# A change to a kernel

A Trainium2 kernel in raw Bass. Each change is traced through the code before it is run; then its result is given, and at the end why.

## The inputs

From the reference program:

~~~python
D_MODEL = 1024
BATCH = 1
SEQ = 256
DEPTH = 1
HEAD_DIM = 64
RWKV_HEADS = 6
RWKV_W = RWKV_HEADS * HEAD_DIM
D_DECAY_LORA = 64
D_AAA_LORA = 64
D_GATE_LORA = 128
RWKV_SPLITS = (RWKV_W, RWKV_W, RWKV_W, D_DECAY_LORA, D_AAA_LORA, D_GATE_LORA)
RWKV_COLS = sum(RWKV_SPLITS)
GN_EPS = 64e-5
NSA_Q_HEADS = 6
NSA_KV_GROUPS = 2
NSA_Q_PER_KV = NSA_Q_HEADS // NSA_KV_GROUPS
NSA_W = NSA_Q_HEADS * HEAD_DIM
NSA_KV_W = NSA_KV_GROUPS * HEAD_DIM
NSA_N_BRANCH = 3
NSA_SPLITS = (NSA_W,) + (NSA_KV_W,) * 6 + (NSA_Q_HEADS * NSA_N_BRANCH,)
NSA_COLS = sum(NSA_SPLITS)
CMP_LEN = 32
CMP_STRIDE = 16
CMP_HIDDEN = 128
SEL_LEN = 64
SEL_TOPK = 16
WINDOW = 512
Q_BLOCK = 64
FORCED_BONUS = 1e3
NEG_INF = -1e30
S5_GROUPS = 16
S5_CH = 16
S5_W = S5_GROUPS * S5_CH
S5_STATE = 64
DT_MIN = 0.001
DT_MAX = 0.1
D_MIX = RWKV_W + NSA_W + S5_W
N_IN = RWKV_COLS + NSA_COLS + S5_W
D_FF = 2816
CONV_W = 3
PLE_DIM = 256
NORM_EPS = 1e-6
DEPTH_2 = 2
N_POOL_LAYERS = DEPTH_2 // 2
ATTN_BLOCK = 128
def setup_inputs(seed=0):
    out = dict(first_inputs(seed))
    for name, value in second_inputs(seed + 1).items():
        if name != "x":
            out[name + "_2"] = value
    return out
def setup_inputs(seed=0):
    import zlib
    import numpy as np
    out = dict(_drawn_inputs(seed))
    spreads = {}
    factors = {'post_mix_norm': 3.738,
     'pre_ffn_norm': 3.498,
     'post_ffn_norm': 4.765,
     'rw_k_k': 7.73,
     'rw_k_a': 4.228,
     'rw_gn_w': 4.828,
     'rw_gn_b': 4.522,
     'cmp_pe_k': 64.0,
     'cmp_pe_v': 8.0,
     's5_lam_re': 64.0,
     's5_lam_im': 25.6,
     's5_log_dt': 26.544,
     's5_b_re': 36.896,
     's5_b_im': 35.752,
     's5_c_re': 36.808,
     's5_c_im': 36.28,
     'conv_b': 3.578,
     'ple_norm': 8.0,
     'ada_b_2': 3.27,
     'norm1_g_2': 7.089,
     'norm2_g_2': 4.892,
     'pool_scale_2': 3.654,
     'kv_norm_g_2': 8.0,
     'kv_ada_b_2': 8.0,
     'ffn_conv_b_2': 8.0}
    for name, (base, spread) in spreads.items():
        noise = np.random.default_rng([zlib.crc32(name.encode()), seed]).standard_normal(out[name].shape)
        drawn = base * np.exp(spread * noise) if base else spread * noise
        out[name] = __import__('jax').numpy.asarray(drawn.astype(out[name].dtype))
    for name, factor in factors.items():
        out[name] = (out[name] * factor).astype(out[name].dtype)
    return out
~~~

## The kernel

This version passes the check below. Parts that the changes do not touch are left out, as marked.

~~~python
import itertools
import math
from contextlib import ExitStack
import concourse.bass as bass
from concourse import mybir
F32 = mybir.dt.float32
F32R = mybir.dt.float32r
ALU = mybir.AluOpType
ACT = mybir.ActivationFunctionType
AX = mybir.AxisListType
P = 128
T = 256
D = 1024
KT = D // P
FF = 2816
FT = FF // P
HD = 64
BANKS = 8
SLOTS = 6
SLOT = 2048
# ... lines 21 to 45 left out
    def emit(self, ins, signal=None, value=None):
        signal = signal or self.own
        ins.then_inc(signal, 1)
        self.count[signal.name] = value or self.count.get(signal.name, 0) + 1
        self.open[signal.name] = (signal, self.count[signal.name])
    def settle(self):
        for signal, value in self.open.values():
            self.eng.wait_ge(signal, value)
        self.open = {}
def two_block_kernel(nc, a, out):
    ctx = ExitStack()
    with ctx:
        sems = {}
        def sem(name):
            if name not in sems:
                sems[name] = ctx.enter_context(nc.semaphore(name))
            return sems[name]
        def sb(name, cols, rows=P):
            return ctx.enter_context(nc.sbuf_tensor(name, [rows, cols], F32))
        def shaped(flat, *dims):
            names = "abcdef"[:len(dims)]
            return flat.rearrange(f"p ({' '.join(names)}) -> p {' '.join(names)}", **dict(zip(names, dims)))
        ident = sb("ident", P)
        steady = ctx.enter_context(nc.sbuf_tensor("steady", [P, P], F32R))
        ones_mean = sb("ones_mean", P)
        head_ones = sb("head_ones", P)
        head_mean = sb("head_mean", P)
        head_center = sb("head_center", P)
        masks = shaped(sb("masks", 6 * P), 6, P)
        U8, L8M, L16M, L32M, U32S, U32I = (masks[:, i, :] for i in range(6))
        scan_keep = sb("scan_keep", T)
        dist = shaped(sb("dist", 2 * T), 2, T)
        late = sb("late", 11 * T)
# ... lines 79 to 85 left out
        cdist = shaped(sb("cdist", 30), 2, NCMP)
        cbias = shaped(sb("cbias", 180), 2, 6, NCMP)
        block3 = sb("block3", 3)
        block2 = sb("block2", 2)
        row_ok = sb("row_ok", 2)
        par = sb("par", 6 * P + 8)
        dt_rows = sb("dt_rows", 2)
# ... lines 93 to 98 stand in the diff
        gsc = sb("gsc", 40)
        pT = shaped(sb("pT", 2 * T), 2, T)
        h = shaped(sb("h", KT * T), KT, T)
        rs = sb("rs", 16)
        gn_small = shaped(sb("gn_small", 24), 2, 3, 2, 2)
        HN, ARENA0, ARENA = SLOTS * SLOT, SLOTS * SLOT + 2 * KT * T, 27520
        def place(name, off, dtype, *dims):
            with ExitStack() as brief:
                if off:
                    brief.enter_context(nc.sbuf_tensor(name + "_offset", [P, off], F32))
                flat = brief.enter_context(nc.sbuf_tensor(name, [P, math.prod(dims)], dtype))
            return shaped(flat, *dims)
        ring = place("ring", 0, F32, SLOTS, SLOT)
        ring_lo = place("ring_lo", 0, F32R, SLOTS, SLOT)
        hn = place("hn", HN, F32, KT, T)
        hn_lo = place("hn_lo", HN, F32R, KT, T)
        hn_hi = place("hn_hi", HN + KT * T, F32R, KT, T)
        hn_pair = place("hn_pair", HN, F32R, KT, 2, T)
        up_lo, up_hi = hn_pair[:, :, 0, :], hn_pair[:, :, 1, :]
        h_last = place("h_last", HN + KT * T, F32, KT, T)
        arena = place("arena", ARENA0, F32, 1, ARENA)[:, 0, :]
        def at(off, *dims):
            n = math.prod(dims)
            assert off + n <= ARENA, (off, dims)
            flat = arena[:, off:off + n]
            return flat if len(dims) == 1 else shaped(flat, *dims)
        def parts(name, off, *dims):
            assert off + math.prod(dims) <= ARENA
            return place(name, ARENA0 + off, F32R, *dims)
# ... lines 128 to 141 left out
        M0 = 7680
        tabC, tabS = at(M0, 8, T), at(M0 + 2048, 8, T)
        BT = at(M0 + 4096, 2, 2, P)
        CT = at(M0 + 4608, 2, 2, P)
        wglu = at(M0 + 5120, 2, 512)
        s5w = at(M0 + 6144, 2, 5, 2, T)
        s5v = at(M0 + 11264, 24, 8)
        bfull = at(M0 + 11456, 2, 8, 16)
        bmul = at(M0 + 11712, 2, 8, 16)
        bdup = at(M0 + 11968, 2, 8, 2, 16)
        cdup = at(M0 + 12480, 2, 2, P)
        ygel = at(M0 + 12992, 2, T)
        s5g = at(M0 + 13504, 2, T)
        powr = at(M0 + 14016, 2, 8)
        ptmp = at(M0 + 14032, 2, 8, P)
        assert M0 + 16080 <= ARENA
        nsc = at(M0 + 17664, 2, 2, T)
        gate_rows = ygel[0:18, 0, :]
        npt = at(M0 + 18688, 2, 4, P)
        NB = M0 + 15312
        otok = at(M0 + 14480, 2, 384)
        chid = at(NB, P)
        hid = at(NB + 768, 2, 32)
        kcT = at(NB + 896, 2, NCMP)
        vbd = at(NB + 928, 2, 3, HD)
        csc = at(NB + 1312, 2, 6, 32)
        cst = at(NB + 1696, 2, 4, 6)
        nst = at(NB + 1744, 4, 4, 2)
# ... lines 170 to 180 stand in the diff
        EB, HB = at(M0, 4, 3, P), at(M0 + 1536, 4, 3, P)
        ST = at(2816, 7, 3, P)
        Pend = at(5632, 3, 8)
        assert M0 + 17664 <= ARENA
        HI0 = ARENA - HI_SLOTS * SLOT
# ... lines 186 to 190 left out
        early_pair = parts("early_hi", M0 + 6144, 2, SLOT)
        early_hi = [early_pair[:, 0, :], early_pair[:, 1, :], parts("early_third", M0 + 17664, 1, SLOT)[:, 0, :]]
# ... lines 193 to 375 left out
        def freed(job):
            return given_back(job) or (bank_free[bank_no[job]], free_rank[job])
# ... lines 378 to 394 left out
        setup_in, small_in = sem("setup_in"), sem("small_in")
        block = ctx.enter_context(nc.Block())
        INV = [("L2", 0, 1, None, 4), ("N2", 1, 0, None, 5), ("L4", 5, 4, None, 6), ("Y1", 4, 7, 7, 8),
               ("T8", 6, 8, 8, 0), ("T8t", 0, None, None, 1), ("Ya", 2, 0, None, 4), ("T16", 1, 4, 0, 5),
# ... lines 399 to 406 stand in the diff
            current = [None]
            ada_left = list(EARLY_ADA)
            ada_open, held = [False], set()
            last_in, ranks, turn_of = {}, [0] * BANKS, [0]
# ... lines 411 to 428 left out
            def opened(job):
                bank = next_bank()
                numbered(job, bank)
                return banks[:, bank, :]
            def held_back():
                bank = next_bank()
                held.add(bank)
# ... lines 436 to 447 left out
            def chunk(key):
                if key not in begun:
                    in_turn(key)
                    begun.add(key)
# ... lines 452 to 466 left out
            def copied(job):
                pe.wait_ge(*freed(job))
            def mm(o, l, r, start=True, stop=True, **k):
                return nc.tensor.matmul(o, l, r, start=start, stop=stop, **k)
            def close(ins, jobs=1):
                ins.then_inc(psum_ready, jobs)
            def turn(job, pieces):
                b, off = opened(job), 0
                for src in pieces:
                    n, m = src.shape[0], src.shape[1]
                    last = nc.tensor.transpose(b[0:m, off:off + n], src, ident[0:n, 0:n])
# ... lines 478 to 709 left out
            def compressed_hidden():
# ... lines 711 to 714 left out
                for lp in range(16):
                    for x in (0, 1):
                        for i in range(4):
                            v, g = i // 2, i % 2
                            pos = col("pe_v" if v else "pe_k", lp).broadcast_to([P, NCMP])
                            last = mm(b[32 * i:32 * i + NCMP, 0:P], pos if x else kcs[:, 2 * v + g, 2 * lp:2 * lp + 225:16],
                                      w1[v][:, lp, :], start=(lp == x == 0), stop=(lp == 15 and x == 1),
                                      tile_position=(0, 32 * i))
# ... lines 723 to 738 left out
            def compressed_scores():
# ... lines 740 to 742 left out
                for s in range(2):
                    halves = [opened(("cs", s, x)) for x in range(2)]
# ... lines 745 to 776 left out
            def compressed_values():
# ... lines 778 to 780 left out
                copied(("vc",))
                for s in range(2):
                    copied(("ct", s))
# ... lines 784 to 796 left out
            for j in range(8):
# ... lines 798 to 801 left out
                elif j == 1:
                    copied(("cmq",))
# ... lines 804 to 806 left out
                elif j == 3:
                    compressed_scores()
                    for i in range(2):
                        copied(("kd", i))
# ... lines 811 to 818 left out
            for i in range(3, 12):
# ... lines 820 to 838 left out
                elif i == 8:
                    pe.wait_ge(sem("kk_sq"), 1)
                    for c in range(3):
                        b = opened(("kks", c))
                        close(mm(b[:, 0:T], head_ones[:, :], W[5][:, c, :]))
                elif i == 10:
                    pe.wait_ge(sem("bonus_in"), 1)
                    for c in range(3):
                        b = opened(("bon", c))
                        close(mm(b[:, 0:T], head_ones[:, :], W[5][:, c, :]))
            nsa_values(11)
            ada()
            pe.wait_ge(sem("otok_ready"), 1)
# ... lines 852 to 858 stand in the diff
                    for b, q in halves:
                        last = mm(b[:, c * P:c * P + P], W[lw][q, c, cut], W[rw][q, c, cut])
                close(last, 2)
            def tokens_out(s, xs):
# ... lines 863 to 885 stand in the diff
                for x in range(4):
                    copied(("tk", s, x))
                b = opened(("mv", s))
                for c in range(3):
                    for p in range(2):
                        o = c * P + p * HD
                        last = mm(b[:, o:o + HD], KEEP[s][0][:, p, c, :], tok4[s][:, 3, c, p * HD:p * HD + HD])
                close(last)
# ... lines 894 to 903 stand in the diff
                    copied(("au", s, p))
                quarters = [(r, slice(32 * r, 32 * r + 32)) for r in range(4) if 4 * s + r < 7]
                heads = [(opened(("H", s, r)), q) for r, q in quarters]
                for c in range(3):
# ... lines 908 to 917 left out
            def receptance(s):
                for p in range(2):
                    copied(("Rb", s, p))
                b = opened(("rt", s))
                for c in range(3):
                    for p in range(2):
                        last = mm(b[64 * p:64 * p + 64, c * P:c * P + P], AU[s][:, c, 0, p * HD:p * HD + HD],
                                  KEEP[s][1][:, p, c, :])
                close(last)
            def state(q):
                s, r = q // 4, q % 4
                copied(("E", s, r))
                copied(("H", 0, 0) if q == 1 else ("st", q - 1))
# ... lines 931 to 935 left out
            def outputs(s):
                for p in range(2):
                    copied(("Rk", s, p))
                b = opened(("ol", s))
                for c in range(3):
                    for p in range(2):
                        last = mm(b[64 * p:64 * p + 64, c * P:c * P + P], AU[s][:, c, 1, p * HD:p * HD + HD],
                                  KEEP[s][1][:, p, c, :], start=(c == 0), stop=False, skip_group_check=True)
                for c in range(3):
                    for p in range(2):
                        last = mm(b[64 * p:64 * p + 64, c * P:c * P + P], tok4[s][:, 3, c, p * HD:p * HD + HD],
                                  KEEP[s][2][:, p, c, :], start=False, stop=False, skip_group_check=True)
                copied(("st", 3 if s == 0 else 6))
                copied(("rt", s))
                for q in range(max(1, 4 * s), 4 * s + 4):
                    for c in range(3):
                        o = c * P + 32 * (q % 4)
                        last = mm(b[:, o:o + 32], ST[:, q - 1, c, :], W[9][:, c, 32 * q:32 * q + 32],
# ... lines 954 to 966 stand in the diff
                    tokens_out(0, (0, 1))
                elif name == "Ya":
                    tokens_out(0, (2, 3))
                elif name == "Yb":
                    gram("MT", 0)
                elif name in ("T8", "T16"):
                    ada()
            gram("Rb", 0)
            gram("Rk", 0)
# ... lines 976 to 984 left out
            gram("MT", 1)
            gram("Rb", 1)
            state(3)
            gram("Rk", 1)
# ... lines 989 to 997 left out
            for s in range(2):
                copied(("ol", s))
# ... lines 1000 to 1015 left out
            for i in range(2):
                copied(("glu", i))
            for c in range(3):
                copied(("oT", c))
            pe.wait_ge(sem("gn_rec"), 1)
            for c, b in enumerate(gw_banks):
                for s in range(2):
                    for p in range(2):
                        last = mm(b[p * HD:p * HD + HD, s * P:s * P + P],
                                  gn_small[:, 1, c, s, p:p + 1].broadcast_to([P, HD]), ident[:, :])
                close(last)
            def spread_kept(i):
# ... lines 1028 to 1032 left out
                for s in range(2):
                    last = mm(banks[:, kept[3], s * P:s * P + P], rs_of(i)[:, 2 + s:3 + s].broadcast_to([P, P]), ident[:, :])
# ... lines 1035 to 1045 left out
            def ffn(f, first, ms):
# ... lines 1047 to 1062 left out
                for m in range(4):
# ... lines 1064 to 1079 left out
                    for c in range(3):
# ... lines 1081 to 1083 left out
                        for i in range(2):
# ... lines 1085 to 1087 left out
                            cut = slice(i * P, i * P + P)
# ... lines 1089 to 1282 left out
            def out_passes(m, bank, ks):
                w = chunk(("do", m // 2))
                cut = slice(128 * (m % 2), 128 * (m % 2) + 128)
# ... lines 1286 to 1326 left out
            def take(job):
                eng.wait_ge(psum_ready, job_no[job] + 1)
                return bank_of(job)
# ... lines 1330 to 1339 left out
        def small_inputs(eng):
# ... lines 1341 to 1347 left out
            for ri, nm in enumerate(("s5_b_re", "s5_b_im")):
                eng.dma_start(bfull[:, ri], a[nm][0].rearrange("(j g) n c -> (g n) j c", g=2)).then_inc(small_in, 16)
            for ri, nm in enumerate(("s5_c_re", "s5_c_im")):
# ... lines 1351 to 1354 left out
        def _(sp):
            sp.dma_start(xtok, a["x"][0].rearrange("(s p) d -> p s d", p=P)).then_inc(setup_in, 16)
            order = sorted(chunk_no, key=chunk_no.get)
            for n, key in enumerate(order):
# ... lines 1359 to 1379 left out
        def _(pool):
            led = Ledger(pool, sem("pool_own"))
# ... lines 1382 to 1392 left out
            led.emit(g.memset(ident[:, :], 0.0), sem("ident_ready"))
            led.emit(g.memset(steady[:, :].bitcast(F32), 1.0), sem("steady_ready"))
            keep_if(ident[:, :], ALU.not_equal, 0, 1, [[-1, P]], 1.0, sem("ident_ready"))
# ... lines 1396 to 1398 left out
            led.emit(g.memset(masks[:, :, :], 1.0))
# ... lines 1400 to 1410 left out
            for m, size in ((U8, 8), (L8M, 8), (L16M, 16), (L32M, 32), (U32S, 32), (U32I, 32)):
# ... lines 1412 to 1414 left out
            led.emit(g.tensor_tensor(low, raw, high.bitcast(F32), ALU.subtract), sem("first_lo"))
            for m, up, strict in ((U8, 1, 1), (L8M, 0, 1), (L16M, 0, 1), (L32M, 0, 1), (U32S, 1, 1), (U32I, 1, 0)):
                keep_if(m, ALU.is_ge, -strict, -1 if up else 1, [[1 if up else -1, P]])
            led.settle()
# ... lines 1419 to 1424 stand in the diff
                            allow_small_or_imprecise_dtypes=True))
            led.emit(g.iota(cdist[:, :, :], pattern=[[P, 2], [-16, NCMP]], base=-31, channel_multiplier=1,
                            allow_small_or_imprecise_dtypes=True))
            keep_if(dist[:, :, :], ALU.is_ge, 0, 1, [[P, 2], [-1, T]], FAR)
# ... lines 1429 to 1433 left out
            for hh, sl in enumerate(nsa_slopes(6)):
# ... lines 1435 to 1444 left out
            while n < T:
                led.settle()
                pc, ps = (powr[:, x, :].unsqueeze(2).broadcast_to([P, 8, n]) for x in range(2))
                lo, hi = slice(0, n), slice(n, 2 * n)
                for tab, (x, y), op in ((tabC, (tabC, tabS), ALU.subtract), (tabS, (tabS, tabC), ALU.add)):
# ... lines 1450 to 1466 left out
            def turned_in(j):
                w = s5w[:, j % 2]
                pool.wait_ge(*freed(("bu", j)))
                led.emit(g.tensor_tensor(w[:, 2, 0, :], w[:, 0, 0, :], w[:, 1, 1, :], ALU.add))
                led.emit(g.tensor_tensor(w[:, 2, 1, :], w[:, 0, 1, :], w[:, 1, 0, :], ALU.subtract), sem("s5_in"))
            turned_in(0)
            for j in range(8):
# ... lines 1474 to 1480 left out
                led.emit(g.tensor_tensor(w[:, 4, 1, :], w[:, 0, 1, :], w[:, 1, 0, :], ALU.add), sem("s5_states"))
# ... lines 1482 to 1493 left out
            for gq in range(4):
                for o in (0, BAND0):
                    led.emit(g.tensor_tensor(bands[:, gq, o:o + P], bands[:, gq, o:o + P], ident[:, :], ALU.subtract),
# ... lines 1497 to 1541 left out
        def _(dve):
# ... lines 1543 to 1563 left out
            def take(job):
                modulation_before(job)
                return take0(job)
# ... lines 1567 to 1569 left out
            def tt(o, x, y, op, signal=None, value=None):
                led.emit(v.tensor_tensor(o, x, y, op), signal, value)
# ... lines 1572 to 1576 left out
            def copy(o, x, signal=None, value=None):
                led.emit(v.tensor_copy(o, x), signal, value)
# ... lines 1579 to 1655 left out
            copy(shaped(dt_wide[0:8, :], 2, HD), dt_rows[0:8, :].unsqueeze(2).broadcast_to([8, 2, HD]), sem("dt_spread"))
# ... lines 1657 to 1752 left out
            def s5_scan(j, between=None):
# ... lines 1754 to 1762 left out
                tt(w[:, 1], w[:, 3], tabS[:, j, :].unsqueeze(1).broadcast_to([P, 2, T]), MUL, sem("s5_out"))
# ... lines 1764 to 1813 left out
            for j in range(8):
# ... lines 1815 to 1828 left out
                elif j == 4:
# ... lines 1830 to 1839 left out
                    for s in range(2):
                        tt(csc[:, s, :, 0:NCMP], csc[:, s, :, 0:NCMP], cst[:, s, 3, :].unsqueeze(2).broadcast_to([P, 6, NCMP]),
                           MUL, sem("cmp_probs"))
                elif j > 4:
                    if j == 5:
                        for s in range(2):
                            b = take(("cpv", s))
                            copy(otok[:, s, :], b[:, 0:384], *freed(("cpv", s)))
                    nsa_round(j - 5)
            s5_y(6)
            for i in range(3, 12):
# ... lines 1851 to 1861 left out
                elif i == 6:
# ... lines 1863 to 1866 left out
                    ts(W[0], W[0], -0.5 * math.exp(-0.5), MUL, -0.5 * math.exp(-0.5), ADD)
                    settle()
                    for c in range(3):
                        led.emit(v.tensor_tensor_scan(W[1][:, c, :], scan_keep[:, :], W[0][:, c, :], 0.0, MUL, ADD))
                    settle()
                    tt(W[0], W[1], W[0], SUB, sem("logs"))
                    for c in range(3):
                        ts(W[4][:, c, :], kk_[:, c, :], col("k_k", c), MUL)
                    settle()
                    tt(W[5], W[4], W[4], MUL, sem("kk_sq"))
                elif i == 7:
                    for c in range(3):
                        placed(("ap", c))
                    ts(W[3], W[3], 0.5, MUL, 0.5, ADD)
                    settle()
                    for c in range(3):
                        ts(W[11][:, c, :], W[3][:, c, :], col("k_a", c), MUL, omka(c), ADD)
                    settle()
                    tt(kk_, kk_, W[11], MUL)
                elif i == 8:
                    for c in range(3):
                        b = take(("kks", c))
                        ts(W[5][:, c, :], b[:, 0:T], 1e-24, ALU.max, signal=freed(("kks", c))[0], value=freed(("kks", c))[1])
                    settle()
                    rec(W[5], W[5], sem("kk_rec"))
                elif i == 9:
                    dve.wait_ge(sem("exps"), 3)
                    tt(W[8], kk_, W[2], MUL)
                    tt(W[9], rr, W[1], MUL)
                    copy(Pend[:, :, :], W[1][:, :, 31::32])
                    dve.wait_ge(sem("kk_root"), 1)
                    tt(W[4], W[4], W[5], MUL)
                    settle()
                    for c in range(3):
                        stt(W[5][:, c, :], rr[:, c, :], col("r_k", c), kk_[:, c, :], MUL, MUL,
                            sem("bonus_in") if c == 2 else None)
                    tt(W[7], W[4], W[3], MUL)
                    stt(W[6].rearrange("p a b -> p (a b)"), W[4].rearrange("p a b -> p (a b)"), -1.0,
                        W[0].rearrange("p a b -> p (a b)"), MUL, MUL)
                    settle()
                    tt(W[7], W[7], W[2], MUL, sem("gram_in"))
                elif i == 10:
                    for c in range(3):
                        b = take(("bon", c))
                        tt(W[11][:, c, :], b[:, 0:T], vv[:, c, :], MUL, *freed(("bon", c)))
            nsa_out(11)
            settle()
            led.emit(v.memset(nst[:, 0, 0, :], 0.0), sem("otok_ready"))
            def over3(m):
# ... lines 1916 to 1954 stand in the diff
            def masked_values(s):
                b = take(("mv", s))
                copy(AM[s][:, :, 1, :], three(b), *freed(("mv", s)))
            def solved(s):
                b = take(("au", s, 0))
                copy(AU[s][:, :, :, 0:HD], shaped(b[:, 0:384], 3, 2, HD), *freed(("au", s, 0)))
            def block(q):
                s, r = q // 4, q % 4
                b = three(take(("H", s, r)))
# ... lines 1964 to 1967 left out
                if q:
                    b = three(take(("E", s, r)))
                    tt(b, b, over3(head_ones[:, :]), MUL)
                    settle()
                    tt(EB[:, r], b, over3(ident[:, :]), ADD, *freed(("E", s, r)))
            def receptance(s):
                b = take(("rt", s))
                cut = slice(s * P, s * P + P)
                tt(W[9][:, :, cut], three(b), W[9][:, :, cut], ADD, *freed(("rt", s)))
                settle()
            def state(q):
                b = three(take(("st", q)))
# ... lines 1980 to 1991 left out
            masked((("MT", 0, U32S), ("Rb", 1, U32I), ("Rk", 2, U32I)), 1)
# ... lines 1993 to 2011 left out
            for c in range(3):
                stt(gw[c], gw[c], col("gn_b", c), W[11][:, c, :], ADD, ADD)
            settle()
            for c in range(3):
                tt(gw[c], gw[c], W[10][:, c, :], MUL, sem("mix_rw"))
# ... lines 2017 to 2201 left out
            def dil_bias(i):
# ... lines 2203 to 2206 left out
                for x in range(2):
                    b = take(("da", i, x))
                    for br in range(3):
                        cut = slice(nk + HD * (br - 1), nk + HD * br) if br else slice(0, nk)
                        stt(dsc[s][:, x, cut], far_dist[:, br - 1, s, :] if br else near_dist[:, s, 0:nk],
                            -float(slopes48[16 * br + 2 * hp + x]), b[:, cut], MUL, ADD,
# ... lines 2213 to 2219 left out
            def dil_out(i):
# ... lines 2221 to 2223 left out
                copy(y, shaped(b[:, P:2 * P], 4, 32))
# ... lines 2225 to 2258 left out
        def _(act_):
# ... lines 2260 to 2263 left out
            def af(o, x, func=ACT.Identity, signal=None, value=None, **k):
                led.emit(nc.scalar.activation(o, x, func, **k), signal, value)
            def sums_before(job):
                while sum_jobs and job_no[sum_jobs[0]] < job_no[job]:
                    aj = sum_jobs.pop(0)
                    af(late_sums if aj[1] else sums, take0(aj), ACT.Identity, *freed(aj))
# ... lines 2270 to 2272 left out
            def reach(job, limit=99):
                sums_before(job)
                while high_done[0] < len(split_order) and limit:
# ... lines 2276 to 2279 left out
                    earlier = before + chunk_order[max(0, chunk_no[key] - SLOTS):max(0, chunk_no[key] - SLOTS + 1)]
                    home_free = ("au", 1, 1) if n < 2 else ("ol", 1)
                    if any(used_at[x] >= job_no[job] for x in earlier) or job_no[job] <= job_no[home_free]:
                        break
# ... lines 2284 to 2291 stand in the diff
                    raw, _, high = chunk_flat(key)
                    af(high, raw, ACT.Identity, sem("hi_ready"))
                    high_done[0] += 1
            def take(job):
                reach(job)
                return take0(job)
# ... lines 2298 to 2300 left out
            def high_part(x_hi, x, **k):
                af(x_hi, x, ACT.Identity, sem("x_high"), **k)
# ... lines 2303 to 2309 left out
            def summed_squares(i, dst_, after):
                sqrt_table()
                for k in range(KT):
                    after(k)
                    o = dst_[:, k, :] if k else take0(("acc", i))[:, 0:T]
# ... lines 2315 to 2318 left out
            def high_parts(i, n, high, bias=lambda k: None, slots=None):
                x = slots or norm_slots(i)
                for k in range(KT):
                    act_.wait_ge(sem("x_scaled"), KT * n + k + 1)
                    high_part(high[:, k, :], x[k % len(x)], **({} if bias(k) is None else {"bias": bias(k)}))
# ... lines 2324 to 2330 left out
            af(h[:, 6:8, :], shaped(b, 2, T), ACT.Identity, *freed(("xT", 3)))
            def early_high(c):
# ... lines 2333 to 2336 left out
                af(high, raw, ACT.Identity, sem("early_hi"))
# ... lines 2338 to 2350 left out
            def rw(i):
                b = take(("rw", i))
                af(zs[:, i, :], b[:, 0:T], ACT.Identity, sem("shift_own"), scale=omm(i))
            def q_(i):
                b = take(("q", i))
                af(qT[:, i, :], b[:, 0:T], ACT.Identity, *freed(("q", i)), scale=0.125)
            def vtok_(s):
                b = take(("vtok", s))
                af(vtok[:, s, :], b[:, 0:T], ACT.Identity, *freed(("vtok", s)))
            def kc_(i):
                b = take(("kc", i))
                for g in range(2):
                    group = b[64 * g:64 * g + 64, :]
                    af(kcs[0:64, 2 * i + g, :], group[:, 0:T])
                    af(kcs[64:128, 2 * i + g, 0:T - 1], group[:, 1:T], ACT.Identity,
# ... lines 2366 to 2386 left out
            act_.wait_ge(*freed(("rw", 9)))
            af(zs[0:64, 9, :], zs[0:64, 9, :], ACT.Tanh, sem("lora_tanh"))
            act_.wait_ge(*freed(("rw", 10)))
# ... lines 2390 to 2392 left out
            for i in range(4):
                q = slice(32 * i, 32 * i + NCMP)
                af(chid[q, :], b[q, 0:P], ACT.Identity, *(freed(("cmq",)) if i == 3 else (None, None)))
            b = shaped(take(("cmph",))[:, 0:P], 4, 32)[:, :, 0:NCMP]
            af(hid[:, 0:2, 0:NCMP], b[:, 0:2, :], ACT.Gelu_apprx_tanh)
            af(hidv[:, :, :, 0:NCMP], b[:, 2:4, :].unsqueeze(2).broadcast_to([P, 2, 3, NCMP]), ACT.Gelu_apprx_tanh,
               *freed(("cmph",)))
            b = take(("kcT",))
            af(kcT[:, :, :], shaped(b[:, 0:30], 2, NCMP), ACT.Identity, *freed(("kcT",)))
# ... lines 2402 to 2413 left out
            def nsa_copy(i):
# ... lines 2415 to 2418 left out
                af(npt[:, u].rearrange("p (a b) c -> p a b c", a=2)[:, :, 0:s + 1, :],
                   shaped(b, 2, 2, P)[:, :, 0:s + 1, :], ACT.Identity, *freed(("np", i)))
            nsa_exp(0)
            for i in range(12):
# ... lines 2423 to 2435 left out
                elif i == 6:
                    for c in range(3):
                        b = take(("wp", c))
                        af(W[0][:, c, :], b[:, 0:T], ACT.Tanh, *freed(("wp", c)), scale=0.5, bias=hw0(c))
                elif i == 7:
                    for c in range(3):
                        b = take(("ap", c))
                        af(W[3][:, c, :], b[:, 0:T], ACT.Tanh, *freed(("ap", c)), scale=0.5, bias=ha0(c))
                    for c in range(3):
                        b = take(("gp", c))
                        af(W[10][:, c, :], b[:, 0:T], ACT.Identity, *freed(("gp", c)))
                    reach(("gp", 2))
                    act_.wait_ge(sem("logs"), 1)
                    af(W[2], W[1], ACT.Exp, sem("exps"), scale=-1.0)
                    af(W[0], W[0], ACT.Exp, sem("exps"))
                    af(W[1], W[1], ACT.Exp, sem("exps"))
                elif i == 8:
                    reach(("kks", 2))
                    act_.wait_ge(sem("kk_rec"), 1)
                    af(W[5], W[5], ACT.Sqrt, sem("kk_root"))
            for c in range(3):
                b = take(("oT", c))
                high_part(hn_hi[:, 3 + c, :], b[:, 0:T])
                af(hn[:, 3 + c, :], b[:, 0:T], ACT.Identity, *freed(("oT", c)))
# ... lines 2460 to 2480 stand in the diff
                b = take(("au", s, 1))
                af(AU[s][:, :, :, HD:P], shaped(b[:, 0:384], 3, 2, HD), ACT.Identity, *freed(("au", s, 1)))
            def outputs(s):
                b = take(("ol", s))
                af(zs[:, 0:3, s * P:s * P + P], shaped(b[:, 0:384], 3, P), ACT.Identity, *freed(("ol", s)))
# ... lines 2486 to 2491 left out
            def ple(m):
                b = take0(("pl", m))
                af(eb[:, m, :], b[:, 0:T], ACT.Identity, *freed(("pl", m)))
            for c in range(3):
                af(zs[:, 3 + c, :], take0(("gm", c))[:, 0:T], ACT.Square, sem("gn_sq"))
            for c in range(3):
                af(zs[:, c, :], bank_of(("gm", c))[:, 0:T], ACT.Identity, *freed(("gm", c)))
# ... lines 2499 to 2507 left out
            def out_squares(i, jobs, y, k0=0):
                sqrt_table()
                for k, job in enumerate(jobs, k0):
# ... lines 2511 to 2513 left out
                    af(y[:, k, :], b[:, 0:T], ACT.Identity, *freed(job))
            def modulate(i, n, high, sh, slots=None):
                high_parts(i, n, high, lambda k: mod[:, sh + k:sh + k + 1], slots)
            def ffn(f):
# ... lines 2518 to 2520 left out
                def own(x, j):
# ... lines 2522 to 2533 left out
                    af(ct[:, j % 2, x, :], b[:, 0:T], ACT.Identity, sem("conv_own"), scale=par[:, w:w + 1],
# ... lines 2535 to 2545 left out
                def half_copy(x, j):
# ... lines 2547 to 2549 left out
                    af(ct[:, j % 2, 1, :], b[:, 0:T], ACT.Identity, sem("half_copied"))
# ... lines 2551 to 2574 left out
            for k in range(KT):
# ... lines 2576 to 2580 left out
                af(h[:, k, :], x[k % 3], ACT.Identity, sem("h_copied"))
# ... lines 2582 to 2595 left out
            for k in range(KT):
                act_.wait_ge(sem("h_ready"), 8 + k + 1)
                high_part(hn_hi[:, k, :], x[k % 3])
                af(h[:, k, :], x[k % 3], ACT.Identity, sem("h_copied"))
# ... lines 2600 to 2619 left out
            def pooled(m):
                b = take(("pp", m))
                high_part(eT_hi[:, m, :], b[:, 0:T], scale=col("pool_scale", m))
                af(b[:, T:2 * T], b[:, 0:T], ACT.Identity, sem("pp_scaled"), scale=col("pool_scale", m))
# ... lines 2624 to 2732 left out
            for k in range(KT):
# ... lines 2734 to 2736 left out
                af(h_last[:, k, :], h[:, k, :], ACT.Identity, sem("h_gained"), scale=col("final", k))
# ... lines 2738 to 2764 left out
~~~

## The check

Each version is built for the chip and then run in the instruction-level simulator with its race detector on. The run must end, and the outputs must be finite and agree with the reference within bounds. A version can fail by a data race, a semaphore race, a deadlock, NaN or inf, wrong values, a read of memory that it has not written, or a refusal by the build. The simulator fills memory that was never written with NaN and refuses most reads of bytes that still belong to an earlier tile.

## Change 1, to the kernel above

~~~diff
--- before.py
+++ after.py
@@ -93,6 +93,7 @@
         dt_wide = sb("dt_wide", P)
         drv = sb("drv", 32)
         cond = sb("cond", KT)
+        chunk_ident = sb("chunk_ident", 32)
         first_gain = sb("first_gain", KT)
         gain_rows = sb("gain_rows", P, KT)
         mod = sb("mod", 112)
@@ -170,11 +171,9 @@
         cpt = (at(M0 + 14032, 2, P), at(NB + P, 2, P))
         hidv = at(M0 + 14288, 2, 3, 32)
         W = [at(M0 + 768 * i, 3, T) for i in range(12)]
-        TM = [[at(M0 + 768 * i, 2, 3, P) for i in range(6)] + [at(M0 + 15360 + 768 * i, 2, 3, P) for i in range(3)],
-              [at(o, 2, 3, P) for o in (2816, 3584, 4352, 5664, 6432, M0 + 17664, M0 + 18432)] +
-              [place("hn_a", HN, F32, 2, 3, P), place("hn_b", HN + KT * T, F32, 2, 3, P)]]
-        KEEP = [[at(M0 + 12288 + 768 * i, 2, 3, P) for i in range(4)],
-                [TM[0][4], TM[0][5], TM[1][7], at(768, 2, 3, P)]]
+        CHUNKS = [at(M0 + 384 * i, 2, 6, 32) for i in range(9)] + [at(M0 + 14592, 2, 6, 32)]
+        KEEP = [[at(M0 + 12288 + 768 * i, 2, 3, P) for i in range(3)],
+                [at(M0 + 3072, 2, 3, P), at(M0 + 3840, 2, 3, P), place("hn_a", HN, F32, 2, 3, P)]]
         tok4 = [at(M0 + 9216, 4, 3, P), at(5664, 4, 3, P)]
         AM = [at(M0 + 10752, 3, 2, P), place("am_1", HN + KT * T, F32, 3, 2, P)]
         AU = [at(M0 + 11520, 3, 2, P), at(1536, 3, 2, P)]
@@ -399,8 +398,7 @@
                ("T16t", 5, None, None, 6), ("Yb", 3, 5, None, 7), ("T32", 6, 7, 5, 9)]
         INV_NEEDS = {"L2": (), "N2": (), "L4": ("L2", "N2"), "Y1": ("L2",), "T8": ("L4", "Y1"), "T8t": ("T8",),
                      "Ya": ("T8",), "T16": ("T8t", "Ya"), "T16t": ("T16",), "Yb": ("T16",), "T32": ("T16t", "Yb")}
-        def tmat(s, i):
-            return KEEP[s][3] if i == 9 else TM[s][i]
+        ON_SCALAR = ("L2", "L4", "T8t", "T16t")
         @block.tensor
         def _(pe):
             landed_count = [0] * SLOTS
@@ -852,7 +850,7 @@
             for c in range(3):
                 turn(("oT", c), [otok[:, s, c * P:c * P + P] for s in range(2)])
             def gram(name, s):
-                lw, rw = {"N": (7, 6), "L": (6, 7), "MT": (8, 6), "Rb": (7, 9), "Rk": (8, 9)}[name]
+                lw, rw = {"MT": (8, 6), "Rb": (7, 9), "Rk": (8, 9)}[name]
                 cut = slice(s * P, s * P + P)
                 halves = [(opened((name, s, p)), slice(64 * p, 64 * p + 64)) for p in range(2)]
                 for c in range(3):
@@ -863,23 +861,34 @@
                 for x in xs:
                     src = (W[6], W[7], W[8], zs[:, 6:9, :])[x]
                     turn(("tk", s, x), [src[:, c, s * P:s * P + P] for c in range(3)])
+            def chunk_grams():
+                halves = [(opened(("NL", p)), slice(64 * p, 64 * p + 64)) for p in range(2)]
+                for x, (lw, rw) in enumerate(((7, 6), (6, 7))):
+                    for s in range(2):
+                        for c in range(3):
+                            o = 192 * x + 32 * (3 * s + c)
+                            for r in range(4):
+                                cut = slice(s * P + 32 * r, s * P + 32 * r + 32)
+                                for p, (b, q) in enumerate(halves):
+                                    last = mm(b[32 * r:32 * r + 32, o:o + 32], W[lw][q, c, cut], W[rw][q, c, cut],
+                                              tile_position=(64 * p, 32 * r))
+                close(last, 2)
             def inverse_step(name, lw, rw):
-                for s in range(2):
-                    if name == "Y1":
-                        pe.wait_ge(sem("tri_ready"), s + 1)
-                    for p in range(2):
-                        if name in ("Ya", "Yb"):
-                            pe.wait_ge(sem("tri_low"), 4)
-                        for needed in INV_NEEDS[name]:
-                            copied((needed, s, p))
-                        b = opened((name, s, p))
-                        for c in range(3):
-                            o = b[:, c * P:c * P + P]
-                            if rw is None:
-                                last = nc.tensor.transpose(o, tmat(s, lw)[:, p, c, :], ident[:, :])
-                            else:
-                                last = mm(o, tmat(s, lw)[:, p, c, :], tmat(s, rw)[:, p, c, :])
-                        close(last)
+                if name == "Y1":
+                    pe.wait_ge(sem("tri_ready"), 1)
+                if name in ("Ya", "Yb"):
+                    pe.wait_ge(sem("tri_low"), 1)
+                for needed in INV_NEEDS[name]:
+                    copied(("inv", needed))
+                b = opened(("inv", name))
+                for p in range(2):
+                    for m in range(6):
+                        o = 192 * p + 32 * m
+                        for r in range(4):
+                            q = slice(32 * r, 32 * r + 32)
+                            right = chunk_ident[q, :] if rw is None else CHUNKS[rw][q, p, m, :]
+                            last = mm(b[q, o:o + 32], CHUNKS[lw][q, p, m, :], right, tile_position=(32 * r, 32 * r))
+                close(last)
             def masked_values(s):
                 for p in range(2):
                     copied(("MT", s, p))
@@ -894,10 +903,13 @@
             def solved(s):
                 copied(("mv", s))
                 for p in range(2):
-                    copied(("T32", s, p))
+                    copied(("inv", "T32"))
                     b = opened(("au", s, p))
                     for c in range(3):
-                        last = mm(b[:, c * P:c * P + P], KEEP[s][3][:, p, c, :], AM[s][:, c, :, p * HD:p * HD + HD])
+                        for r in range(4):
+                            q = slice(32 * r, 32 * r + 32)
+                            last = mm(b[q, c * P:c * P + P], CHUNKS[9][q, p, 3 * s + c, :],
+                                      AM[s][q, c, :, p * HD:p * HD + HD], tile_position=(32 * r, 32 * r))
                     close(last)
             def blocks(s):
                 for p in range(2):
@@ -954,13 +966,8 @@
                                   start=False, stop=(q == 4 * s + 3), skip_group_check=True)
                 close(last)
             pe.wait_ge(sem("gram_in"), 1)
-            for s in range(2):
-                gram("N", s)
-                gram("L", s)
+            chunk_grams()
             pe.wait_ge(sem("tri_first"), 4)
-            for s in range(2):
-                for p in range(2):
-                    copied(("N", s, p))
             for name, lw, rw, _add, _dst in INV:
                 inverse_step(name, lw, rw)
                 if name == "Y1":
@@ -1419,6 +1426,14 @@
             led.emit(g.tensor_tensor(L32M, L32M, L16M, ALU.subtract))
             led.settle()
             led.emit(g.tensor_tensor(L16M, L16M, L8M, ALU.subtract))
+            for r in range(4):
+                q = slice(32 * r, 32 * r + 32)
+                led.settle()
+                led.emit(g.tensor_copy(chunk_ident[q, :], ident[q, q]))
+            for r in range(1, 4):
+                q = slice(32 * r, 32 * r + 32)
+                led.settle()
+                led.emit(g.tensor_copy(masks[q, 0:4, 0:32], masks[q, 0:4, q]))
             keep_if(row_ok[:, :], ALU.is_ge, -31, 1, [[P, 2]])
             led.emit(g.memset(shaped(scan_keep[:, :], 8, 32)[:, :, 0], 0.0))
             led.emit(g.iota(dist[:, :, :], pattern=[[P, 2], [-1, T]], base=0, channel_multiplier=1,
@@ -1916,39 +1931,34 @@
                 return m.unsqueeze(1).broadcast_to([P, 3, P])
             def three(b):
                 return shaped(b[:, 0:384], 3, P)
-            for s in range(2):
-                for p in range(2):
-                    b = take(("N", s, p))
-                    tt(TM[s][0][:, p], three(b), over3(U8), MUL, *freed(("N", s, p)))
-                for p in range(2):
-                    b = take(("L", s, p))
-                    tt(TM[s][1][:, p], three(b), over3(L8M), MUL, sem("tri_first"))
-            settle()
-            for s in range(2):
-                for p in range(2):
-                    tt(TM[s][7][:, p], TM[s][0][:, p], over3(ident[:, :]), ADD, sem("tri_ready") if p else None)
+            def each(m, n):
+                return m[:, 0:32].unsqueeze(1).broadcast_to([P, n, 32])
+            def both(x):
+                return x.rearrange("p a b c -> p (a b) c")
+            for p in range(2):
+                b = take(("NL", p))
+                tt(CHUNKS[0][:, p], shaped(b[:, 0:192], 6, 32), each(U8, 6), MUL, sem("tri_first"))
+                tt(CHUNKS[1][:, p], shaped(b[:, 192:384], 6, 32), each(L8M, 6), MUL, sem("tri_first"))
+            settle()
+            tt(both(CHUNKS[7]), both(CHUNKS[0]), each(chunk_ident, 12), ADD, sem("tri_ready"))
             def masked(names, s):
                 for name, k, m in names:
                     for p in range(2):
                         b = take((name, s, p))
                         tt(KEEP[s][k][:, p], three(b), over3(m), MUL, *freed((name, s, p)))
             for name, _l, _r, add, to in INV:
-                for s in range(2):
-                    for p in range(1 if add is None else 2):
-                        b = take((name, s, p))
-                        if add is None:
-                            copy(tmat(s, to)[:, p], three(b), *freed((name, s, p)))
-                        else:
-                            tt(tmat(s, to)[:, p], three(b), tmat(s, add)[:, p], ADD, *freed((name, s, p)))
+                if name not in ON_SCALAR:
+                    b = shaped(take(("inv", name))[:, 0:384], 12, 32)
+                    if add is None:
+                        copy(both(CHUNKS[to]), b, *freed(("inv", name)))
+                    else:
+                        tt(both(CHUNKS[to]), b, both(CHUNKS[add]), ADD, *freed(("inv", name)))
                 if name == "N2":
-                    for s in range(2):
-                        for p in range(2):
-                            dve.wait_ge(*freed(("L", s, p)))
-                            tt(TM[s][2][:, p], TM[s][3][:, p], over3(L16M), MUL)
+                    for p in range(2):
+                        dve.wait_ge(*freed(("NL", p)))
+                    tt(both(CHUNKS[2]), both(CHUNKS[3]), each(L16M, 12), MUL)
                     settle()
-                    for s in range(2):
-                        for p in range(2):
-                            tt(TM[s][3][:, p], TM[s][3][:, p], over3(L32M), MUL, sem("tri_low"))
+                    tt(both(CHUNKS[3]), both(CHUNKS[3]), each(L32M, 12), MUL, sem("tri_low"))
             masked((("MT", 0, U32S), ("Rb", 1, U32I), ("Rk", 2, U32I)), 0)
             for k in range(3, 8):
                 low_part(k - 3, hn_lo[:, k, :], hn[:, k, :], hn_hi[:, k, :])
@@ -2284,8 +2294,7 @@
                     if n in (0, 2):
                         act_.wait_ge(psum_ready, job_no[home_free] + 1)
                     if n < 2:
-                        act_.wait_ge(*freed(("T32", 1, 0)))
-                        act_.wait_ge(*freed(("T32", 1, 1)))
+                        act_.wait_ge(*freed(("inv", "T32")))
                     for x in before:
                         act_.wait_ge(*chunk_used[x])
                     act_.wait_ge(*chunk_landed[key])
@@ -2460,21 +2469,19 @@
             for m in range(2):
                 gone(("glu", m))
                 high_part(hn_hi[:, 6 + m, :], hn[:, 6 + m, :])
-            for s in range(2):
-                for p in range(2):
-                    act_.wait_ge(sem("tri_first"), 2 * s + p + 1)
-                    b = take(("L", s, p))
-                    af(TM[s][3][:, p], shaped(b[:, 0:384], 3, P), ACT.Identity, *freed(("L", s, p)))
+            for p in range(2):
+                act_.wait_ge(sem("tri_first"), 2 * p + 2)
+                b = take(("NL", p))
+                af(CHUNKS[3][:, p], shaped(b[:, 192:384], 6, 32), ACT.Identity, *freed(("NL", p)))
             def tokens_out(s, xs):
                 for x in xs:
                     b = take(("tk", s, x))
                     o = AM[s][:, :, 0, :] if x == 0 else tok4[s][:, x]
                     af(o, shaped(b[:, 0:384], 3, P), ACT.Identity, *freed(("tk", s, x)))
             for name, _l, _r, add, dst_ in INV:
-                if add is None:
-                    for s in range(2):
-                        b = take((name, s, 1))
-                        af(tmat(s, dst_)[:, 1], shaped(b[:, 0:384], 3, P), ACT.Identity, *freed((name, s, 1)))
+                if name in ON_SCALAR:
+                    b = take(("inv", name))
+                    af(CHUNKS[dst_].rearrange("p a b c -> p (a b c)"), b[:, 0:384], ACT.Identity, *freed(("inv", name)))
                 if name in ("Y1", "Ya"):
                     tokens_out(0, (0, 1) if name == "Y1" else (2, 3))
             def solved(s):
~~~

### Trace

1. Hunks in order.
 - New SBUF tensor `chunk_ident` [128,32].
 - `TM` goes. `CHUNKS` are ten [128,2,6,32] arena views. `KEEP` loses its fourth entries.
 - `tmat` goes. `ON_SCALAR` names L2, L4, T8t, T16t.
 - PE: `gram` loses N and L. `chunk_grams` opens two banks ("NL",p). `inverse_step` uses one bank per step and 32x32 tiles. `solved` uses 32-row tiles.
 - Pool: copies into `chunk_ident` and `masks[q,0:4,0:32]`.
 - DVE: 32-wide masks, and only the non-scalar steps. ACT: the "NL" copy and the `ON_SCALAR` steps. The wait in `reach` becomes ("inv","T32").

2. Space. `chunk_ident` adds 128 bytes per partition. Placed region: 12288 + 4096 + 27520 = 43904 columns. Visible tensors: 768 (ident, steady, four squares) + 768 + 256 + 512 + 2816 + 210 + 7 + 776 + 2 + 128 + 32 + 8 + 8 + 128 + 112 + 40 + 512 + 2048 + 16 + 24 = 9171, and 9203 with the new one. That is 53107 columns, 212428 bytes, against about 208 KiB usable. The margin is a few hundred bytes, less whatever lines 79-85 allocate. Those are left out; they may be only views of `late`. This remains a risk, not a finding.

3. Arena overlap. `CHUNKS[0..8]` cover M0 to M0+3456, inside W[0] to W[4]. `CHUNKS[9]` is M0+14592 to M0+14976, after `KEEP[0][2]`, which ends at M0+14592. Are W[0..4] still live? Their last readers are DVE operations before `sem("gram_in")` (W[4] and W[0] in the `W[6]` stt, W[3] and W[2] in the `W[7]` operations). `settle()` precedes the final `W[7]` write, and PE waits on gram_in before the NL job that DVE takes. W[6] starts at M0+4608, untouched. `KEEP[1][0]` at M0+3072 overlaps `CHUNKS[8]`, whose readers are the T8 matmul and the T8 addition. DVE writes `KEEP[1][0]` only in `masked(...,1)`, after T32. `otok`, at M0+14480 to 15248, overlaps `CHUNKS[9]`. Its oT transposes precede T32 on PE, and DVE writes slot 9 after `take(("inv","T32"))`.

4. `chunk_grams` geometry. For x=0, s=0, c=0, r=0, p=0, the operands are W[7][0:64,0,0:32] and W[6] likewise, with output b[0:32,0:32] at tile (0,0). For x=1, s=1, c=2, r=3, p=1, the operand start is 64, the token cut is 224:256, the output is rows 96:128, columns 352:384, tile (64,96). Row start and column start match the operands. The two row tiles p use different banks. Every matmul starts and stops alone at its own columns, so clearing `has_written` loses no sum. `close(last, 2)` follows both opens; the Trainium skill's TensorE page gives in-order matmul completion, so the last one covers both banks.

5. Do the diagonal blocks suffice? U8, L8M, L16M and L32M all keep pairs within one 32-token block, hence the former products are block diagonal too. Columns are m = 3s+c. `inverse_step` writes 192p+32m, and `both(...)` gives index 6p+m, equal to 12 blocks of 32. `solved` reads `[q, p, 3*s+c, :]`, K=32, M=32, with right side [32,2,64], N=128. Consistent.

6. The transpose steps use `CHUNKS[lw].T @ chunk_ident[q,:]`, which is the block transpose. Pool copies `ident[q,q]` for r=0..3 into rows 32r, all four partition groups being written.

7. Masks. L16M minus L8M is emitted, then `led.settle()` opens the r=0 trip, so the mask copies at r=1..3 read settled data. Trip r=1 moves columns 32:64 of rows 32:64 to columns 0:32; r=3 moves 96:128. Source and destination are disjoint, and row group 0 is already in place. `U32S`, `U32I` (4, 5) are not in 0:4, so `masked` stays right. Is there an order from these copies to DVE? The last copy stays in `open` until a later settle, such as the one in `while n < T`, and the `s5_in` emissions follow. DVE's scan work depends on those before INV. PE reads `chunk_ident` only after DVE results. No other printed line reads the four altered masks.

8. NL sharing. DVE reads bank p twice, raising `tri_first` to 2 and then 4. ACT waits `2 * p + 2`, that is 2 and 4, so it never reads a bank beside DVE. ACT alone frees the bank, once. PE waits `tri_first` 4 before L2; that covers CHUNKS[0] and [1] for both p.

9. Step order by hand. L2: ACT writes 4. N2: DVE writes 5, then waits for `freed(("NL", p))` for both p, reads 3 into 2, settles, and overwrites 3 with `tri_low`=1. L4 waits on L2 and N2; ACT writes 6. Y1 waits `tri_ready` 1; its addend 7 comes from DVE before that signal, so DVE's own read is ordered through PE. T8 needs L4 and Y1; DVE adds 8 into 0. T8t: ACT writes 1, whose PE readers L2 and N2 finished. Ya waits `tri_low` 1, which covers slot 2 as well; DVE overwrites ACT's 4 after L4 and Y1. T16 adds 0 into 5, T16t writes 6, Yb writes 7, and T32 adds 5 into 9. Each reuse follows PE's `copied` and the taker's psum_ready wait. Clean.

10. Deadlock? ACT goes NL, L2, L4, tokens (0,1), T8t, tokens (2,3), T16t. PE issues L2, N2, L4, Y1, tokens, T8, T8t, Ya, tokens. The orders agree. DVE's NL wait inside N2 needs only ACT work already unblocked by `tri_first`. The `reach` wait on T32 requires job numbers beyond ("au",1,1), later in PE order. `next_bank` is left out.

11. PSUM conflict: `tile_position=(32 * r, 32 * r)` puts four row tiles into one bank, as does `solved`. The PSUM page quotes a vendor warning that different row tiles may not access one bank at once, while its measured error is for one bank and quadrant. Here row tile r writes only partitions 32r to 32r+31, so quadrants never coincide. The pairing with the quadrant rule closes it for the measured hazard, yet a checker that works by whole bank would object. This is the riskiest point.

12. Operands: DVE additions use at most one PSUM input and SBUF start partition 0; ACT writes fp32 SBUF. Pool touches only SBUF. The rearranges merge contiguous dims.

13. Weighing: no printed line shows a missing wait, wrong index or dead operand. What remains is the four-row-tile bank of step 11, closed by the disjoint output `b[q, ...]`, and the margin of a few hundred bytes with unseen lines. The forecast is a pass, with a bank conflict as the main alternative.

Verdict before the run: it passes the check (chance of passing: 72 in 100).

### Result

The version passed the check. It also gave the right result on a Trainium2 chip.

## Why change 1 passed

A near version failed with a data race:

~~~text
RaceCondition: Serialization hazard (Pool instruction with Q7 core 2 reading SBUF partitions 32-47 then Pool instruction with Q7 core 0 reading SBUF partitions 32-47): the earlier instruction is Pool instruction #49 and engine Pool is only synchronized with Pool instructions through #48 when the current instruction issues; two Q7 cores both reading, or both writing, the same 16 SBUF partitions at the same time can corrupt data and hang the Pool engine (seen on trn2 hardware). Make the Pool engine wait for the earlier instruction's completion before it issues the current one.
Earlier instruction:
[cut]
~~~

From that version to this one:

~~~diff
--- before.py
+++ after.py
@@ -1429,8 +1429,9 @@
             for r in range(4):
                 q = slice(32 * r, 32 * r + 32)
+                led.settle()
                 led.emit(g.tensor_copy(chunk_ident[q, :], ident[q, q]))
-            led.settle()
             for r in range(1, 4):
                 q = slice(32 * r, 32 * r + 32)
+                led.settle()
                 led.emit(g.tensor_copy(masks[q, 0:4, 0:32], masks[q, 0:4, q]))
             keep_if(row_ok[:, :], ALU.is_ge, -31, 1, [[P, 2]])
~~~

The easiest place to break was the pair of Pool copy loops. The deciding rule is in the message: Pool must wait for an earlier instruction's completion before another Q7 core reads the same 16 partitions. Cores count from the operand's start partition. A full-height instruction uses core 2 for partitions 32-47, while `g.tensor_copy(chunk_ident[q, :], ident[q, q])` at r=1 starts at 32, so core 0 reads them.

In the near version nothing separated the four `chunk_ident` copies from `tensor_tensor(L16M, L16M, L8M, ...)`. The message names #49, synchronized only through #48. That is likely this subtraction, since a `led.settle()` stands just before it. The later instruction is likely the r=1 copy.

The passing version puts `led.settle()` inside both loops. Each copy therefore waits for all earlier Pool work. In the mask loop this also separates consecutive slices whose start changes from 32 to 64 to 96. What separates the last mask copy from the full-height `keep_if(row_ok...)` is in left-out lines, so it is not shown.

On PE, four row tiles share one bank, but `b[q, ...]` gives each its own 32-partition quadrant. The PSUM page reports the row-tile collision as measured within one bank and quadrant, while the vendor warning it quotes covers the whole bank. The chip result was right.

The trace in hindsight. The pass is supported by steps 8 and 9, which order the shared NL banks and the slot reuse, and by step 11, which finds disjoint quadrants. The real risk was only half met: step 7 notes `led.settle()` for "settled data", and steps 6 and 12 pass over the Pool copies without asking which Q7 core serves each partition.

Recounted, step 2 gives 53107 columns, 212428 bytes and a margin of a few hundred. Its doubt about the left-out allocations is settled by the build, and step 11's doubt about a whole-bank checker by the pass. Step 5 rests on left-out mask lines, step 7's Pool-to-DVE order on a guess about unseen dependencies, and step 10 on an unseen `next_bank`.

To carry over. When Pool instructions are added on partition slices, work out which Q7 core serves each 16 partitions from each operand's start, and require a completion wait or an explicit drain before a later instruction with a different start reads partitions that the earlier one reads, or writes partitions that it writes, even if both only read.
